# A change to a kernel

A Trainium2 kernel in Tile. Each change is traced through the code before it is run; then its result is given, and at the end why.

## The inputs

From the reference program:

~~~python
D_MODEL = 1024
BATCH = 1
SEQ = 256
DEPTH = 1
N_MEM = 256
HEAD_DIM = 64
FOX_HEADS = D_MODEL // HEAD_DIM
FOX_W = FOX_HEADS * HEAD_DIM
SB_HEADS = D_MODEL // HEAD_DIM
SB_W = SB_HEADS * HEAD_DIM
LRU_W = D_MODEL
LRU_BLOCKS = D_MODEL // HEAD_DIM
LRU_BW = LRU_W // LRU_BLOCKS
LRU_CONV = 4
LRU_C = 8.0
MEM_HEADS = 4
MEM_HD = D_MODEL // MEM_HEADS
MEM_W = MEM_HEADS * MEM_HD
N_BRANCH = 4
BRANCH_W = D_MODEL
D_FF = ((8 * D_MODEL // 3 + 255) // 256) * 256
FFN_CONV = 3
Q_BLOCK = 128
EPS = 1e-6
N_IN = 3 * FOX_W + FOX_HEADS + 2 * LRU_W + 3 * SB_W + MEM_W + N_BRANCH * D_MODEL
DEPTH_2 = 2
GRID_W = 64
CTX_LEN = 256
N_HEADS = 8
N_KV_HEADS = 2
HEAD_DIM_2 = 128
Q_PER_KV = N_HEADS // N_KV_HEADS
ROPE_THETA = 10000.0
GLA_HEADS = 4
GLA_DK = D_MODEL // 2 // GLA_HEADS
GLA_DV = D_MODEL // GLA_HEADS
GLA_RANK = 16
GLA_TAU = 16.0
GLA_CHUNK = 64
CONV_CH = D_MODEL
CONV_WIDTH = 31
D_FF_2 = -(-8 * D_MODEL // (3 * 256)) * 256
ALPHA = (2.0 * DEPTH_2) ** 0.25
def setup_inputs(seed=0):
    out = dict(first_inputs(seed))
    for name, value in second_inputs(seed + 1).items():
        if name != "x":
            out[name + "_2"] = value
    return out
def setup_inputs(seed=0):
    import zlib
    import numpy as np
    out = dict(_drawn_inputs(seed))
    spreads = {}
    factors = {'attn_norm_g': 6.676,
     'mem_norm_g': 8.0,
     'fox_q_norm_g': 8.0,
     'fox_k_norm_g': 8.0,
     'lru_conv_b': 5.65,
     'lru_b_a': 8.0,
     'lru_b_x': 8.0,
     'mem_q_norm_g': 8.0,
     'mem_k_norm_g': 8.0,
     'b_gate': 8.0,
     'ffn_norm_g': 4.93,
     'ffn_conv_b': 8.0,
     'ctx_2': 8.0,
     'c_ctx_2': 8.0,
     'b_ada_2': 6.706,
     'q_norm_2': 8.0,
     'k_norm_2': 8.0,
     'w_att_o_2': 7.4,
     'gla_w_a2_2': 8.0,
     'gla_b_a_2': 8.0,
     'gla_norm_2': 8.0,
     'conv_b_dw_2': 8.0,
     'conv_ln_g_2': 8.0,
     'conv_ln_b_2': 8.0}
    for name, (base, spread) in spreads.items():
        noise = np.random.default_rng([zlib.crc32(name.encode()), seed]).standard_normal(out[name].shape)
        drawn = base * np.exp(spread * noise) if base else spread * noise
        out[name] = jnp.asarray(drawn.astype(out[name].dtype))
    for name, factor in factors.items():
        out[name] = (out[name] * factor).astype(out[name].dtype)
    return out
~~~

## The kernel

This version passes the check below. Parts that the changes do not touch are left out, as marked.

~~~python
import math
from contextlib import ExitStack, contextmanager
from itertools import chain
import numpy as np
import concourse.bass as bass
import concourse.tile as tile
from concourse import mybir
F32 = mybir.dt.float32
F32R = mybir.dt.float32r
I32 = mybir.dt.int32
U8 = mybir.dt.uint8
AF = mybir.ActivationFunctionType
ALU = mybir.AluOpType
AX = mybir.AxisListType
P = 128
D = 1024
T = 256
KT = 8
FT = 22
EPS = 1e-6
ALPHA = 4.0 ** 0.25
# ... lines 22 to 24 left out
for _n, _w in (("foxq", D), ("foxk", D), ("foxv", D), ("foxf", 16), ("lrux", D), ("lrug", D),
               ("sbq", D), ("sbk", D), ("sbv", D), ("memq", D), ("gates", 4 * D)):
    C1[_n] = (_o, _o + _w)
    _o += _w
C2 = {}
_o = 0
for _n, _w in (("k", 256), ("v", 256), ("kg", 512), ("vg", D), ("glr", 32), ("q", D), ("qg", 512),
# ... lines 32 to 39 stand in the diff
         ("foxq", "F", 8), ("foxk", "F", 8), ("foxv", "V", 8),
         ("sbq", "F", 8), ("sbk", "F", 8), ("sbv", "V", 8), ("memq", "F", 8)]
    p += [(f"gb{n}", "F", 16) for n in range(4)]
    p += [("out", "F", 8), ("gu", "F", 2 * FT), ("dn", "D", 24)]
    for l in range(2):
# ... lines 45 to 51 stand in the diff
        o += n
    return pos, o
POS, NUNITS = _plan()
PV = {}
_o = 0
for _n, _w in (("attn_g", 8), ("mem_g", 8), ("bf", 1), ("fqg", 2), ("fkg", 2), ("lcw", 32), ("lcb", 8), ("lba", 8),
               ("lbx", 8), ("lam", 8), ("mqg", 2), ("mkg", 2), ("bgate", 32), ("ffn_g", 8), ("fcw", 66), ("fcb", 22),
               *[(f"{n}{l}", w) for l in range(2) for n, w in (
                   ("qn", 1), ("kn", 1), ("gn", 2), ("dw", 248), ("dwb", 8), ("clg", 8), ("clb", 8),
                   ("l1g", 8), ("l1b", 8), ("l2g", 8), ("l2b", 8), ("bada", 48))],
               ("c", 16)):
    PV[_n] = (_o, _o + _w)
    _o += _w
# ... lines 65 to 71 stand in the diff
CB = {}
_o = 0
for _n, _w in (("b64", P), ("nT", P), ("nones", P), ("cmask", T), ("smask", P), ("samask", P)):
    CB[_n] = (_o, _o + _w)
    _o += _w
NCB = _o
def _consts():
    c = np.zeros((P, NCC), np.float32)
    c1 = np.zeros((P, NCB), np.float32)
    i = np.arange(P)
    def put(n, v):
        d, t = (c, CC) if n in CC else (c1, CB)
        d[:, t[n][0]:t[n][1]] = v
    put("ident", np.eye(P))
# ... lines 86 to 92 stand in the diff
    put("smask", (i[:, None] < i[None]).astype(np.float32))
    put("samask", np.where(i[:, None] < i[None], 0.0, -BIG))
    t = np.arange(T)
    inv = 10000.0 ** (-np.arange(0, 64, 2, dtype=np.float32) / np.float32(64))
    inv = inv.astype(np.float32)
    ang = np.concatenate([(t // 64).astype(np.float32)[:, None] * inv, (t % 64).astype(np.float32)[:, None] * inv], -1)
    co, si = np.cos(ang).T, np.sin(ang).T
    put("cosx", np.concatenate([co, co], 0))
    put("sinx", np.concatenate([-si, si], 0))
    g = np.zeros((P, len(LEVELS), P), np.float32)
    for n, s in enumerate(LEVELS):
# ... lines 104 to 108 left out
def _pack(x):
    ws = np.zeros((NUNITS, P, 1024), np.float32)
    def f(m):
        return m.reshape(KT, P, m.shape[1] // P, P).transpose(2, 1, 0, 3)
    def putf(name, m):
        u = f(m)
        ws[POS[name]:POS[name] + len(u)] = u.reshape(len(u), P, 1024)
    def putpair(name, a, b):
        u = np.stack([f(a), f(b)], 1)
        u = u.reshape(-1, P, 1024)
        ws[POS[name]:POS[name] + len(u)] = u
    def putv(name, m):
# ... lines 121 to 137 stand in the diff
    putv("memv", wk[:, D:])
    for n in ("lrux", "lrug", "foxq", "foxk", "sbq", "sbk", "memq"):
        putf(n, w[:, slice(*C1[n])])
    for n in ("foxv", "sbv"):
        putv(n, w[:, slice(*C1[n])])
    g = w[:, slice(*C1["gates"])]
    for n in range(4):
        putpair(f"gb{n}", g[:, n * D:(n + 1) * D], x["w_branch"][0, n])
# ... lines 146 to 152 stand in the diff
        def col(n):
            return w[:, slice(*C2[n])]
        def per_head(m):
            return m.reshape(D, -1, P)[:, :, order].reshape(D, -1)
# ... lines 157 to 161 left out
        putv(f"vg{l}", col("vg"))
        gl = np.zeros((D, P), np.float32)
# ... lines 164 to 166 left out
        glu = col("glu")
        putpair(f"glu{l}", glu[:, D:], glu[:, :D])
        ga = col("gates")
        for n, o in enumerate(("w_att_o_2", "w_gla_o_2", "w_conv_o_2")):
# ... lines 171 to 177 stand in the diff
        v = v.reshape(-1, P).T
        a, b = PV[n]
        pv[:, a:a + v.shape[1]] = v
    vec("attn_g", x["attn_norm_g"][0])
    vec("mem_g", x["mem_norm_g"][0])
    pv[:16, PV["bf"][0]] = x["b_forget"][0]
    for n, k in (("fqg", "fox_q_norm_g"), ("fkg", "fox_k_norm_g")):
        pv[:64, PV[n][0]] = x[k][0]
        pv[64:, PV[n][0] + 1] = x[k][0]
# ... lines 187 to 210 left out
    cc = np.stack([x["c_2"][0].reshape(KT, P), x["c_ctx_2"].reshape(KT, P)], -1)
    pv[:, PV["c"][0]:PV["c"][1]] = cc.transpose(1, 0, 2).reshape(P, 16)
    wl = np.zeros((P, 2, KT, P), np.float32)
# ... lines 214 to 217 left out
    wff = x["w_in"][0][:, slice(*C1["foxf"])].reshape(KT, P, 16).transpose(1, 0, 2)
# ... lines 219 to 225 left out
    tok = np.stack([fm(x["x"][0]), fm(x["mem"][0]), fm(x["ctx_2"][0])])
# ... lines 227 to 231 left out
def run(*gens):
    for g in gens:
        for _ in g:
            pass
def step(g, n):
    for _ in range(n):
        if next(g, g) is g:
            return False
    return True
def weave(*parts):
    live = list(parts)
    while live:
        live = [(g, n) for g, n in live if step(g, n)]
# ... lines 245 to 255 left out
class Builder:
    AHEAD = 2
    def __init__(self, tc, a, ctx, order=None):
        self.tc, self.nc, self.a, self.ctx = tc, tc.nc, a, ctx
        self.n_lo = 0
        self.lo_pool = (3, 5)
        self.order, self.asked, self.ready = order, [], []
        self.n_ready = 0
# ... lines 264 to 269 stand in the diff
        self.stp = ep(name="stp", bufs=1, space=bass.MemoryType.PSUM)
    def act(self, out, in_, f=AF.Copy, **k):
        return self.nc.scalar.activation(out, in_, f, **k)
    def tt(self, out, a, b, op, eng=None):
        return (eng or self.nc.vector).tensor_tensor(out=out, in0=a, in1=b, op=op)
    def stt(self, out, a, s, b, op0, op1):
        return self.nc.vector.scalar_tensor_tensor(out=out, in0=a, scalar=s, in1=b, op0=op0, op1=op1)
# ... lines 277 to 279 left out
    def mm(self, out, l, r, start=True, stop=True, **k):
# ... lines 281 to 290 left out
    def cst(self, n):
        if n in CC:
            return self.cc[:, slice(*CC[n])]
        return self.cb[:, slice(*CB[n])]
    @contextmanager
    def pool(self, name, side=None):
        kw = {} if side is None else {"side": side}
        with self.tc.tile_pool(name=name, bufs=1, reuse_waits="tile", **kw) as p:
            yield p
    @contextmanager
    def phase(self, name, t1=6, t2=6, t4=0):
        old = getattr(self, "tmp", None)
        with self.pool(name) as p:
            self.tmp = (p, {"t1": t1, "t2": t2, "t4": t4})
            yield p
        self.tmp = old
    def t(self, name, w=T, rows=P):
        p, bufs = self.tmp
        tag = "t1" if w <= T else "t2" if w <= 512 else "t4"
        return p.tile([rows, w], F32, tag=tag, name=name, bufs=bufs[tag])
# ... lines 311 to 316 left out
    def split(self, src, hi, lo, eng=None):
        self.act(hi, src)
        self.tt(lo, src, hi.bitcast(F32), ALU.subtract, eng or self.lo_eng())
# ... lines 320 to 322 left out
    def unit(self, idx, n=1024):
        if self.order is None:
            self.asked.append((idx, n))
            return Null(), Null()
        assert self.order[len(self.asked)] == (idx, n)
        self.asked.append((idx, n))
        while self.n_ready < min(len(self.asked) + self.AHEAD, len(self.order)):
            self.ready.append(self.load(*self.order[self.n_ready]))
            self.n_ready += 1
        return self.ready.pop(0)
    def load(self, idx, n):
        raw = self.wp.tile([P, 1024], F32, tag="raw", name="raw", bufs=3)
# ... lines 335 to 340 left out
    def mm3(self, o, w, x, nk, xk, first=True, last=True):
        hi, lo = w
        xh, xl = x
        c = lambda t, k: t[:, k * P:(k + 1) * P]
        for k in range(nk):
            self.mm(o, c(hi, k), xh(xk + k), start=first and k == 0, stop=False)
        for k in range(nk):
            self.mm(o, c(hi, k), xl(xk + k), start=False, stop=False)
        for k in range(nk):
            self.mm(o, c(lo, k), xh(xk + k), start=False, stop=last and k == nk - 1)
    def pair(self, name, i, h, n=2):
        hh, hl = h
        ps = self.mmp.tile([P, 512], F32, tag="mm", name="mm")
# ... lines 354 to 357 left out
    def proj_pair(self, name, ft, ha, hb, N):
        out = []
        ps = None
        for j, (hh, hl) in enumerate((ha, hb)):
            if N == 512 or j == 0:
                ps = self.mmp.tile([P, 512], F32, tag="mm", name="mm")
            o = ps[:, :N] if N == 512 else ps[:, j * N:(j + 1) * N]
            w = self.unit(POS[name] + 2 * ft + j)
            self.mm3(o, w, (lambda k, hh=hh: hh[:, k], lambda k, hl=hl: hl[:, k]), KT, 0)
            out.append(o)
        return out
    def tok(self, name, c, h):
        hh, hl = h
        w = [self.unit(POS[name] + 2 * c + j) for j in range(2)]
        ps = self.mmp.tile([P, 512], F32, tag="mm", name="mm")
        for t in range(2):
            n = 0
            for x, part in ((hh, 0), (hl, 0), (hh, 1)):
                for k in range(KT):
                    wk = w[k // 4][part][:, (k % 4) * T:(k % 4 + 1) * T]
                    self.mm(ps[:, t * T:(t + 1) * T], x[:, k, t * P:(t + 1) * P], wk, start=n == 0, stop=n == 23)
                    n += 1
        return ps.rearrange("p (t c) -> p t c", t=2)
    def rsqrt(self, ps, w, n):
        v, r, t = self.t("nv", w), self.t("nr", w), self.t("nt", w)
        self.ts(v, ps, 1.0 / n, EPS, ALU.mult, ALU.add)
        self.ts(r.bitcast(I32), v.bitcast(I32), -0.5, float(0x5F377000), ALU.mult, ALU.add)
        for c in (1.5009, 1.5000006):
            self.tt(t, r, r, ALU.mult)
            self.stt(t, t, -0.5, v, ALU.mult, ALU.mult)
# ... lines 388 to 394 stand in the diff
        ps = self.st()[:, :T]
        self.mm(ps, self.ones(), s)
        return ps
    def total_sq(self, x):
        ps = self.st()[:, :T]
        for f in range(0, KT, 4):
# ... lines 401 to 403 left out
            self.tt(a, a, b, ALU.add)
            for j in range(2):
                self.mm(ps, self.ones(), a[:, j * T:(j + 1) * T], start=f + j == 0, stop=f + j == 5)
        return ps
    def rms_h(self, x, g, hh, hl):
        r = self.rsqrt(self.total_sq(x), T, D)
        for f in range(KT):
            t = self.t("ht")
            self.stt(t, x[:, f], self.pvc(g, f), r, ALU.mult, ALU.mult)
            self.split(t, hh[:, f], hl[:, f])
# ... lines 414 to 417 left out
    def modulate(self, x, xc, sc, sh, hh, hl):
        r = self.ln_core(x, xc)
        for f in range(KT):
            t = self.t("ht")
            self.stt(t, xc[:, f], sc[:, f:f + 1], r, ALU.mult, ALU.mult)
            self.act(hh[:, f], t, AF.Identity, bias=sh[:, f:f + 1])
            self.stt(hl[:, f], t, sh[:, f:f + 1], hh[:, f].bitcast(F32), ALU.add, ALU.subtract)
    def post(self, z, g, b):
        r = self.ln_core(z, z)
        for f in range(KT):
            t = self.t("ht")
            self.stt(t, z[:, f], self.pvc(g, f), r, ALU.mult, ALU.mult)
            self.act(z[:, f], t, AF.Identity, bias=self.pvc(b, f))
    def attend(self, q, segs, vt, nd, evac):
        nk = len(segs) * T
        nkt = nk // P
        prs = []
        for qt in range(2):
# ... lines 436 to 442 left out
            self.act(pr[:, :nk], ps[:, :nk], AF.Exp, bias=nm, accum_out=sm)
            self.nc.vector.reciprocal(rs, sm)
            self.ts(pr[:, :nk], pr[:, :nk], rs, None, ALU.mult)
            prs.append(pr)
        pts = []
        for i in range(0, nkt, 2):
            ps = self.ps("pt")
            for kt in range(i, i + 2):
                for qt in range(2):
                    o = (kt - i) * T + qt * P
                    self.nc.tensor.transpose(ps[:, o:o + P], prs[qt][:, kt * P:(kt + 1) * P], self.cst("ident"))
            pt = self.t("ptsb", 512)
            (self.act if i == 0 else self.nc.vector.tensor_copy)(pt, ps)
            pts.append(pt)
        ov = self.ps("av")
        for d in range(nd):
            for kt in range(nkt):
# ... lines 460 to 498 stand in the diff
            weave((fox, 2), (self.branch(1, h, yl, acc, False), 1))
            ys = newy()
            stick = self.stick(h, ys, bp)
            step(stick, 3)
            bf = self.branch(0, h, yf, acc, False)
            weave((stick, 3), (bf, 1))
            run(bf)
            run(self.branch(2, h, ys, acc, False))
            mx = newy()
# ... lines 508 to 518 stand in the diff
                self.act(gp[:, 2:], pg)
                c = self.t("cv")
                w = lambda i: self.pvc("fcw", i * FT + ft)
                self.ts(c, gp[:, 0:T], w(0), self.pvc("fcb", ft), ALU.mult, ALU.add)
                self.stt(c, gp[:, 1:1 + T], w(1), c, ALU.mult, ALU.add)
# ... lines 524 to 530 stand in the diff
        for f in range(KT):
            self.act(mx[0][:, f], acc[:, f], scale=0.5)
            self.stt(mx[1][:, f], acc[:, f], 0.5, mx[0][:, f].bitcast(F32), ALU.mult, ALU.subtract)
    def gated(self, name, ft, h, y, acc, first, bias):
        pg, py = self.proj_pair(name, ft, h, y, T)
        t = self.t("gt")
        self.act(t, pg, AF.Tanh, bias=bias, scale=0.5)
        if first:
            self.stt(acc[:, ft], t, 1.0, py, ALU.add, ALU.mult)
        else:
            self.stt(t, t, 1.0, py, ALU.add, ALU.mult)
            self.tt(acc[:, ft], acc[:, ft], t, ALU.add, self.nc.gpsimd)
    def branch(self, n, h, y, acc, first):
        for ft in range(KT):
            self.gated(f"gb{n}", ft, h, y, acc, first, self.hbg[:, n * 8 + ft:n * 8 + ft + 1])
            yield
    def mem_kv(self, mh, mk, mv):
        for f in range(0, KT, 2):
            self.mem_norm(self.pair("memk", f, mh), mk[:, f:f + 2], self.pvs("mkg"))
            yield
            self.act(mv[:, :, f * P:f * P + T], self.tok("memv", f // 2, mh))
            yield
    def mem(self, h, mk, mv, y):
        for f in range(0, KT, 2):
            mq = self.t("mq", 512).rearrange("p (f n) -> p f n", n=T)
            self.mem_norm(self.pair("memq", f, h), mq, self.mqg)
            self.attend([mq[:, 0], mq[:, 1]], [[mk[:, f], mk[:, f + 1]]],
                        lambda kt, d: mv[:, kt, (f + d) * P:(f + d + 1) * P], 2,
                        lambda ov: [self.psplit(ov[:, d * T:(d + 1) * T], y[0][:, f + d], y[1][:, f + d])
                                    for d in range(2)])
            yield
    def mem_norm(self, ps, out, g):
        raw, sq = self.t("hraw", 512), self.t("hsq", 512)
# ... lines 564 to 571 left out
    def lru(self, h, y, bp):
        nc = self.nc
        for f in range(0, KT, 2):
            ps = self.pair("lrux", f, h)
            xc = bp.tile([P, 2, T], F32, tag="xc", name="xc", bufs=2)
# ... lines 577 to 598 left out
    def lru_tile(self, f, xc, ga, y):
        nc = self.nc
        ps = self.ps("lr")
# ... lines 602 to 608 left out
        self.act(av, nl, AF.Exp, scale=-1.0)
# ... lines 610 to 613 left out
        self.tt(ix, ix, th, ALU.mult)
        nc.vector.tensor_tensor_scan(out=th, data0=av, data1=ix, initial=0.0, op0=ALU.mult, op1=ALU.add)
        self.stt(th, th, 0.25, ga, ALU.mult, ALU.mult)
        self.split(th, y[0][:, f], y[1][:, f])
    def fox(self, h, y, bp):
        nc = self.nc
        ps = self.st()
        wf = self.wff
        n = 0
        for x, w in ((h[0], wf[0]), (h[1], wf[0]), (h[0], wf[1])):
            for k in range(KT):
                self.mm(ps[:16, :T], w[:, k * 16:(k + 1) * 16], x[:, k], start=n == 0, stop=n == 23)
                n += 1
        z, e = self.t("fz", rows=16), self.t("fe", rows=16)
        ncf = bp.tile([16, T], F32, tag="ncf", name="ncf")
        self.act(z, ps[:16, :T], AF.Identity, bias=self.pvc("bf")[:16])
# ... lines 630 to 636 stand in the diff
        def norm(ps, tag, g):
            raw, sq = self.t("hraw", 512), self.t("hsq", 512)
            self.act(raw, ps)
            self.act(sq, ps, AF.Square)
            st = self.st()
            self.mm(st, self.cst("b64"), sq)
            r = self.rsqrt(st, 512, 64)
            out = [bp.tile([P, 2, T], F32, tag=f"{tag}{i}", name=f"{tag}{i}", bufs=2) for i in range(2)]
            for i in range(2):
                self.stt(flat(out[i]), raw, g[:, i:i + 1], r, ALU.mult, ALU.mult)
            return out
        spare = (64, 0)
        for f in range(0, KT, 2):
            qz = norm(self.pair("foxq", f, h), "qz", self.fqg)
            for i, row in enumerate(spare):
                nc.gpsimd.memset(qz[i][row:row + 1], 1.0)
            yield
# ... lines 654 to 682 left out
                nc.tensor.transpose(pt[:, o:o + P], s[:, c:c + P], self.cst("ident"))
# ... lines 684 to 688 left out
        self.act(out, out, AF.Exp, scale=-1.0)
# ... lines 690 to 701 left out
    def stick(self, h, y, bp):
        nc = self.nc
        for f in range(0, KT, 2):
# ... lines 705 to 714 left out
            for j in range(2):
                pts = [self.stick_head(qz[half][:, j], k[:, j]) for half in range(2)]
                self.av_pair(y, f + j, v, j, pts)
                yield
    def stick_head(self, q, k):
# ... lines 720 to 722 left out
        self.mm(z[:, :T], k[:, :P], q)
        self.mm(z[:, T:384], k[:, P:], q[:, P:], start=False, skip_group_check=True)
        e = self.t("se", 384)
        self.softplus_abs(e, z[:, :384])
        self.stt(e, z[:, :384], 0.0, e, ALU.max, ALU.add)
        self.tt(dg(e), dg(e), self.cst("smask").unsqueeze(1).to_broadcast([P, 2, P]), ALU.mult, nc.gpsimd)
        kw = dict(start=False, stop=True, skip_group_check=True)
        self.mm(z[:, :T], self.cst("nT"), e[:, :T], **kw)
        self.mm(z[:, P:T], self.cst("nones"), e[:, T:384], **kw)
        self.mm(z[:, T:384], self.cst("nT"), e[:, T:384], **kw)
        w = self.t("sw", 384)
        self.tt(dg(w), dg(z[:, :384]), self.cst("samask").unsqueeze(1).to_broadcast([P, 2, P]), ALU.add)
# ... lines 735 to 778 stand in the diff
                if k < KT - 1:
                    yield
            s = self.cp.tile([P, T], F32, tag="adas", name="adas")
            self.act(s, ps[:, :T])
            pt = ps[:, T:]
            for b in range(2):
                nc.tensor.transpose(pt[:, b * P:(b + 1) * P], s[:, b * P:(b + 1) * P], self.cst("ident"))
            for v in range(2):
                src = pt.rearrange("p (b j c) -> p j b c", b=2, j=4)[:, :, :, v]
                o = PV[f"bada{l}"][0] + g * 8
                self.tt(out[v][:, g * 8:(g + 1) * 8].rearrange("p (j b) -> p j b", b=2), src,
                        self.pv[:, o:o + 8].rearrange("p (j b) -> p j b", b=2), ALU.add)
# ... lines 791 to 793 left out
            yield
    def qk_norm(self, ps, out, g):
        raw, sq = self.t("hraw", 512), self.t("hsq", 512)
# ... lines 797 to 809 left out
    def gla_in(self, l, h, bp, with_q):
# ... lines 811 to 813 left out
        vg = [None, None]
# ... lines 815 to 822 left out
        def pair(hp):
# ... lines 824 to 829 left out
            vg[hp] = bp.tile([P, 2, 512], F32, tag="vg", name="vg", bufs=2)
# ... lines 831 to 834 left out
    def kv_in(self, l, h, bp, tag=""):
# ... lines 836 to 838 left out
        self.act(vt, self.tok(f"v{l}", 0, h))
        return kt, vt
    def gates_cum(self, glr, hp):
        nc = self.nc
        cum = self.t("cum", 1024).rearrange("p (d h n) -> p d h n", d=2, h=2)
        for d in range(2):
            ps = self.ps("gz")
            for i in range(2):
                hd = 2 * hp + i
                self.mm(ps[:, i * T:(i + 1) * T], self.w2[:, d, hd * P:(hd + 1) * P], glr)
            e = self.t("ge", 512)
            self.softplus_abs(e, ps)
            self.stt(e, ps, 0.0, e, ALU.min, ALU.subtract)
            for i in range(2):
# ... lines 853 to 859 stand in the diff
        nc = self.nc
        cum = self.gates_cum(glr, hp)
        yield
        if new_S is not None:
            self.gla_state(hp, qk, vg, cum, new_S)
            yield
        qkp = qk[:, 2 * hp:2 * hp + 2]
# ... lines 867 to 869 left out
        for li, sz in enumerate(LEVELS):
            nb = T // (2 * sz)
            F = self.t("gF", 1024).rearrange("p (h w n) -> p h w n", h=2, w=2)
            for i in range(2):
                v = lambda t: t.rearrange("p (b two s) -> p b two s", two=2, s=sz)
                B, C, FQ, FK = v(cum[:, 0, i]), v(cum[:, 1, i]), v(F[:, i, 0]), v(F[:, i, 1])
# ... lines 876 to 896 left out
        ps = self.ps("ga").rearrange("p (h b n) -> p h b n", h=2, n=P)
# ... lines 898 to 933 left out
    def gla_state(self, hp, qk, vg, cum, S):
# ... lines 935 to 938 left out
        self.act(w, w, AF.Exp, scale=1.0 / 16.0)
        for d in range(2):
            self.tt(w[:, d], w[:, d], qk[:, 2 * hp:2 * hp + 2, 1], ALU.mult)
        for i in range(2):
            hd = 2 * hp + i
            pt = self.ps("gt")
            for d in range(2):
                for jt in range(2):
                    c = (2 * d + jt) * P
                    nc.tensor.transpose(pt[:, c:c + P], w[:, d, i, jt * P:(jt + 1) * P], self.cst("ident"))
            kt = self.t("gkt", 512)
            self.act(kt, pt)
            ps = self.ps("gs").rearrange("p (d n) -> p d n", d=2)
            for d in range(2):
                for jt in range(2):
                    c = (2 * d + jt) * P
# ... lines 955 to 965 stand in the diff
                     for c in "hl")
    def ctx_memory(self, l, h, bp, keep):
        qk, vg, glr, gates, pairs = self.gla_in(l, h, bp, False)
        S = keep.tile([P, 2, 4, T], F32, tag="ct", name="S")
        run(gates, pairs[0])
        cum = self.gates_cum(glr, 0)
        self.gla_state(0, qk, vg, cum, S)
        run(pairs[1])
        cum = self.gates_cum(glr, 1)
        self.gla_state(1, qk, vg, cum, S)
        kt, vt = self.kv_in(l, h, keep)
        return kt, vt, S
    def attention(self, l, h, y, kt, vt, mem, bp):
        nd = 1
        for f in range(0, KT, 2):
            q = bp.tile([P, 2, T], F32, tag="q", name="q", bufs=2)
# ... lines 982 to 993 left out
        for ft, yp in enumerate(yps):
# ... lines 995 to 1002 left out
    def glu(self, l, h, yps):
        nc = self.nc
        for ft, yp in enumerate(yps):
            pg, pa = self.proj_pair(f"glu{l}", ft, h, h, T)
            t = self.t("gt")
            self.act(t, pg, AF.Tanh, scale=0.5)
            nc.gpsimd.memset(yp[:, :15], 0.0)
            nc.gpsimd.memset(yp[:, 15 + T:], 0.0)
            self.stt(yp[:, 15:15 + T], t, 1.0, pa, ALU.add, ALU.mult)
            yield
    def mix(self, l, h, x, ada, mem, bp, keep, then=None):
        nc = self.nc
        self.act(x, x, scale=ALPHA)
        qk, vg, glr, gates, pairs = self.gla_in(l, h, bp, True)
        S = mem[2] if mem else None
        new_S = None if mem else keep.tile([P, 2, 4, T], F32, tag="S", name="S")
        gla = [self.gla_pair(l, hp, qk, vg, glr, S, new_S) for hp in range(2)]
        run(gates)
        kt, vt = self.kv_in(l, h, bp if mem else keep, "x" if mem else "")
        if mem:
            self.rope(kt)
# ... lines 1024 to 1031 stand in the diff
                yield
        att = self.attention(l, h, ya, kt, vt, mem, bp)
        conv = self.conv(l, yps, ca)
        side = chain(pairs[0], self.glu(l, h, yps), pairs[1])
        step(att, 1)
        for i in range(16):
            step(att, 1)
            step(side, 1)
            if i >= 4:
                step(gla[0], 1)
# ... lines 1042 to 1047 stand in the diff
            step(g0, 1)
            step(conv, 2)
        run(gla[1], g0)
        yg = newy()
        for f in range(0, KT, 2):
# ... lines 1053 to 1055 left out
            for j in range(2):
                sj = s[:, j * T:(j + 1) * T]
                self.tt(sj, sj, qk[:, f // 2, j], ALU.mult, nc.gpsimd)
                self.split(sj, yg[0][:, f + j], yg[1][:, f + j])
            step(conv, 2)
        g1 = gated(1, yg)
        step(g1, 3)
        run(conv)
        yc = newy()
        r = self.ln_core(ca, ca)
        for f in range(KT):
            t = self.t("ht")
            self.stt(t, ca[:, f], self.pvc(f"clg{l}", f), r, ALU.mult, ALU.mult)
            self.act(t, t, AF.Silu, bias=self.pvc(f"clb{l}", f))
            self.split(t, yc[0][:, f], yc[1][:, f])
        run(g1, gated(2, yc))
# ... lines 1072 to 1074 left out
        self.halve(acc, mx)
        for f in range(0, KT, 2):
            ps = self.pair(f"out{l}", f, mx)
            for j in range(2):
                self.stt(x[:, f + j], ps[:, j * T:(j + 1) * T], ada[:, 16 + f + j:17 + f + j], x[:, f + j],
# ... lines 1080 to 1119 stand in the diff
            self.ts(t, self.pvs(n), 0.5, None, ALU.mult)
        self.spl, e = c("spl", 8), c("spe", 8)
        self.softplus_abs(e, self.pvs("lam"))
        self.ts(self.spl, self.pvs("lam"), 0.0, None, ALU.min)
        self.tt(self.spl, e, self.spl, ALU.subtract)
        self.ts(self.spl, self.spl, 4.0, None, ALU.mult)
        self.fqg = c("fqgs", 2)
        self.ts(self.fqg, self.pvs("fqg"), 0.125, None, ALU.mult)
        self.mqg = c("mqgs", 2)
        self.ts(self.mqg, self.pvs("mqg"), 1.0 / 16.0, None, ALU.mult)
        self.qns = c("qns", 2)
        for l in range(2):
            self.ts(self.qns[:, l:l + 1], self.pvc(f"qn{l}"), P ** -0.5, None, ALU.mult)
        self.hm = c("hm", 2)
        nc.gpsimd.memset(self.hm, 0.0)
        nc.gpsimd.memset(self.hm[:64, 0:1], 0.125)
        nc.gpsimd.memset(self.hm[64:, 1:2], 0.125)
        for l in range(2):
            self.ts(self.pvs(f"dw{l}"), self.pvs(f"dw{l}"), 0.5, None, ALU.mult)
        self.sc = cp.tile([P, KT, 32], F32, tag="sc", name="sc")
        nc.gpsimd.memset(self.sc, 0.0)
        self.act(self.sc[:, :, 0:2], self.pvs("c").rearrange("p (k v) -> p k v", v=2), AF.Silu)
class Tiles:
    def __init__(self, t):
        self.t = t
    def __getitem__(self, i):
        return self.t[i[1]][(i[0],) + i[2:]]
def program(tc, a, out, stage, order):
    nc = tc.nc
    with ExitStack() as ctx:
        b = Builder(tc, a, ctx, order)
# ... lines 1151 to 1184 stand in the diff
def build(tc, a, out, stage="all"):
    order = program(Null(), Null(), Null(), stage, None)
    program(tc, a, out, stage, order)
def kernel(**inputs):
    import concourse.bacc as _bacc
    from concourse.bass_utils import run_bass_kernel_spmd as _run
# ... lines 1191 to 1199 left out
    return np.ascontiguousarray(got.transpose(2, 1, 0).reshape(1, T, D))
~~~

## The check

Each version is built for the chip and then run in the instruction-level simulator with its race detector on. The run must end, and the outputs must be finite and agree with the reference within bounds. A version can fail by a data race, a semaphore race, a deadlock, NaN or inf, wrong values, a read of memory that it has not written, or a refusal by the build. The simulator fills memory that was never written with NaN and refuses most reads of bytes that still belong to an earlier tile. Tile gives a tile its slot at its first write; tiles of one tag take their slots in the order in which the code first writes them, while other ready work may be reordered; a deadlock over slots is found when the kernel is built. The race detector takes semaphore waits and drains, with what follows from them, as order. Queue order serves between TensorE's matmuls and transposes, except in the row-tile case below; on another engine it does not order a compute instruction's write after an earlier compute instruction's read, whatever the distance. It also counts as data races, when nothing orders them, two engines on one PSUM bank and 32-partition quadrant, reads included; two matmuls from different row tiles of one tiling mode into one bank and quadrant; and two Pool instructions in which different Q7 cores both read or both write the same 16 partitions, the cores being counted from each operand's start partition. A wait on an engine's compute instruction covers its earlier compute instructions. Most reads of SBUF or PSUM bytes last written under another tensor's name are refused, padding included.

## Change 1, to the kernel above

~~~diff
--- before.py
+++ after.py
@@ -32,8 +32,7 @@
                ("r", D), ("glu", 2 * D), ("gates", 3 * D)):
     C2[_n] = (_o, _o + _w)
     _o += _w
-HALVES = ((6, 5), (6, 5))
-WHOLE = ((8, 8, 6),)
+CHUNKS = (8, 8, 6)
 LEVELS = (128, 64, 32, 16, 8, 4, 2, 1)
 def _plan():
     p = [("memk", "F", 8), ("memv", "V", 8), ("lrux", "F", 8), ("lrug", "F", 8),
@@ -45,7 +44,7 @@
         p += [(f"k{l}", "F", 2), (f"v{l}", "V", 2), (f"kg{l}", "F", 4), (f"vg{l}", "V", 8), (f"glr{l}", "F", 1),
               (f"q{l}", "F", 8), (f"qg{l}", "F", 4), (f"r{l}", "F", 8), (f"glu{l}", "F", 16)]
         p += [(f"gb{n}_{l}", "F", 16) for n in range(3)]
-        p += [(f"out{l}", "F", 8), (f"gu{l}", "F", 2 * FT), (f"dn{l}", "D", 32 if l == 0 else 24)]
+        p += [(f"out{l}", "F", 8), (f"gu{l}", "F", 2 * FT), (f"dn{l}", "D", 24)]
     pos, o = {}, 0
     for name, _, n in p:
         pos[name] = o
@@ -65,7 +64,7 @@
 NPV = _o
 CC = {}
 _o = 0
-for _n, _w in (("ident", P), ("ones", T), ("cosx", T), ("sinx", T)):
+for _n, _w in (("ident", P), ("cosx", T), ("sinx", T)):
     CC[_n] = (_o, _o + _w)
     _o += _w
 NCC = _o
@@ -86,7 +85,6 @@
     put("b64", i[:, None] // 64 == i[None] // 64)
     put("nT", -(i[:, None] >= i[None]).astype(np.float32))
     put("nones", -1.0)
-    put("ones", 1.0)
     m = np.zeros((P, T), np.float32)
     m[:, P:] = np.where(i[None] <= i[:, None], 0.0, -BIG)
     put("cmask", m)
@@ -121,17 +119,15 @@
         n = m.shape[1] // T
         u = m.reshape(2, 4, P, n, T).transpose(3, 0, 2, 1, 4).reshape(2 * n, P, 1024)
         ws[POS[name]:POS[name] + len(u)] = u
-    def putd(name, m, sets):
-        o, k0 = POS[name], 0
-        for chunks in sets:
-            for ft in range(KT):
-                k = k0
-                for n in chunks:
-                    blk = m[k * P:(k + n) * P, ft * P:(ft + 1) * P]
-                    ws[o, :, :n * P] = blk.reshape(n, P, P).transpose(1, 0, 2).reshape(P, n * P)
-                    k += n
-                    o += 1
-            k0 += sum(chunks)
+    def putd(name, m):
+        o = POS[name]
+        for ft in range(KT):
+            k = 0
+            for n in CHUNKS:
+                blk = m[k * P:(k + n) * P, ft * P:(ft + 1) * P]
+                ws[o, :, :n * P] = blk.reshape(n, P, P).transpose(1, 0, 2).reshape(P, n * P)
+                k += n
+                o += 1
     w = x["w_in"][0]
     wk = x["w_mem_kv"][0]
     putf("memk", wk[:, :D])
@@ -146,7 +142,7 @@
     putf("out", x["w_out"][0])
     up = x["w_up"][0]
     putpair("gu", up[:, :FT * P], up[:, FT * P:])
-    putd("dn", x["w_down"][0], WHOLE)
+    putd("dn", x["w_down"][0])
     order = np.concatenate([np.arange(0, P, 2), np.arange(1, P, 2)])
     for l in range(2):
         w = x["w_in_2"][l]
@@ -171,7 +167,7 @@
             putpair(f"gb{n}_{l}", ga[:, n * D:(n + 1) * D], x[o][l])
         putf(f"out{l}", x["w_out_2"][l])
         putpair(f"gu{l}", x["w_ff_gate_2"][l], x["w_ff_up_2"][l])
-        putd(f"dn{l}", x["w_ff_down_2"][l], HALVES if l == 0 else WHOLE)
+        putd(f"dn{l}", x["w_ff_down_2"][l])
     wa = x["w_ada_2"].reshape(2, KT, P, 6, 1024).transpose(0, 3, 1, 2, 4).reshape(96, P, 1024)
     pv = np.zeros((P, NPV), np.float32)
     def vec(n, v):
@@ -264,6 +260,12 @@
         ep = lambda **k: ctx.enter_context(tc.tile_pool(**k))
         self.cp = ep(name="cp", bufs=1)
         self.wp = ep(name="wp", bufs=3)
+        cp = self.cp
+        self.cc = cp.tile([P, NCC], F32, tag="cc", name="cc")
+        self.pv = cp.tile([P, NPV], F32, tag="pv", name="pv")
+        self.gm = cp.tile([P, len(LEVELS), P], U8, tag="gm", name="gm")
+        self.ones_t = cp.tile([P, T], F32, tag="ones", name="ones")
+        self.nc.gpsimd.memset(self.ones_t, 1.0)
         self.mmp = ep(name="mmp", bufs=3, space=bass.MemoryType.PSUM)
         self.adp = ep(name="adp", bufs=1, space=bass.MemoryType.PSUM)
         self.atp = ep(name="atp", bufs=3, space=bass.MemoryType.PSUM)
@@ -388,7 +390,7 @@
             self.stt(r, t, c, r, ALU.add, ALU.mult)
         return r
     def ones(self):
-        return self.cst("ones")[:, :P]
+        return self.ones_t[:, :P]
     def total(self, x):
         s = self.t("fsum")
         self.nc.vector.tensor_reduce(out=s, in_=x.rearrange("p f n -> p n f"), axis=AX.X, op=ALU.add)
@@ -460,39 +462,50 @@
                 self.mm(ov[:, d * T:(d + 1) * T], vt(kt, d), pts[kt // 2][:, kt % 2 * T:kt % 2 * T + T], start=kt == 0,
                         stop=kt == nkt - 1)
         evac(ov)
-    def block1(self, xt, fill):
+    def block1(self, xt, ct):
         nc = self.nc
         with self.pool("b1") as bp, self.phase("b1t", t1=7, t2=7):
-            hh = bp.tile([P, KT, T], F32R, tag="hh", name="hh")
-            hl = bp.tile([P, KT, T], F32R, tag="hl", name="hl")
-            h = (hh, hl)
             def newy():
                 return tuple(Tiles([bp.tile([P, T], F32R, tag="y" + c, name="y" + c, bufs=16) for _ in range(KT)])
                              for c in "hl")
-            self.cb = bp.tile([P, NCB], F32, tag="cb", name="cb")
             memt = bp.tile([P, KT, T], F32, tag="acc", name="memt")
-            nc.sync.dma_start(memt, self.a["tok"][1])
+            for i in range(0, KT, 2):
+                nc.sync.dma_start(memt[:, i:i + 2], self.a["tok"][1, :, i:i + 2])
+            nc.sync.dma_start(self.pv, self.a["pv"])
             mh = newy()
             self.rms_h(memt, "mem_g", *mh)
-            self.rms_h(xt, "attn_g", hh, hl)
+            mk = bp.tile([P, KT, T], F32, tag="mk", name="mk")
+            mv = bp.tile([P, 2, D], F32, tag="mv", name="mv")
+            kv = self.mem_kv(mh, mk, mv)
+            step(kv, 1)
+            nc.sync.dma_start(xt, self.a["tok"][0])
+            h = self.new_h()
+            self.rms_h(xt, "attn_g", *h)
+            self.setup()
+            self.cb = bp.tile([P, NCB], F32, tag="cb", name="cb")
+            nc.sync.dma_start(self.cb, self.a["cst1"])
             wr = self.t("wfr", P)
-            nc.scalar.dma_start(self.cb, self.a["cst1"])
-            nc.scalar.dma_start(wr, self.a["wff"].rearrange("p k c -> p (k c)"))
+            nc.sync.dma_start(wr, self.a["wff"].rearrange("p k c -> p (k c)"))
             self.wff = [bp.tile([P, P], F32R, tag=f"wff{q}", name=f"wff{q}") for q in "hl"]
             self.split(wr, *self.wff, eng=nc.vector)
-            mk = bp.tile([P, KT, T], F32, tag="mk", name="mk")
-            mv = bp.tile([P, 2, D], F32, tag="mv", name="mv")
-            run(self.mem_kv(mh, mk, mv))
+            run(kv)
+            nc.sync.dma_start(ct, self.a["tok"][2])
             acc = bp.tile([P, KT, T], F32, tag="acc", name="acc")
             ym = newy()
-            mem = self.mem(h, mk, mv, ym)
-            run(mem)
+            run(self.mem(h, mk, mv, ym))
             self.wl = bp.tile([P, 2, KT, P], F32, tag="mk", name="wl")
-            nc.scalar.dma_start(self.wl, self.a["wl"])
+            nc.sync.dma_start(self.wl, self.a["wl"])
+            gf = bp.tile([P, len(LEVELS), P], F32, tag="mv", name="gf")
+            nc.sync.dma_start(gf, self.a["gm"])
+            nc.vector.tensor_copy(self.gm, gf)
             yl = newy()
             lru = self.lru(h, yl, bp)
             step(lru, 1)
-            weave((self.branch(3, h, ym, acc, True), 1), (lru, 1))
+            b3 = self.branch(3, h, ym, acc, True)
+            for _ in range(8):
+                step(b3, 1)
+                step(lru, 1)
+            run(b3, lru)
             yf = newy()
             fox = self.fox(h, yf, bp)
             step(fox, 3)
@@ -508,11 +521,9 @@
             self.halve(acc, mx)
             for f in range(0, KT, 2):
                 self.residual(xt, self.pair("out", f, mx), f)
-        with self.pool("b1f") as bp, self.phase("b1ft", t1=10, t2=4):
-            hh = bp.tile([P, KT, T], F32R, tag="hh", name="hh")
-            hl = bp.tile([P, KT, T], F32R, tag="hl", name="hl")
-            self.rms_h(xt, "ffn_g", hh, hl)
-            step(fill, 8)
+            h = self.new_h()
+            self.rms_h(xt, "ffn_g", *h)
+        with self.pool("b1f") as bp, self.phase("b1ft", t1=10, t2=6):
             def hidden(ft, pg):
                 gp = bp.tile([P, 2 + T], F32, tag="gp", name="gp", bufs=3)
                 nc.gpsimd.memset(gp[:, :2], 0.0)
@@ -524,7 +535,8 @@
                 self.stt(c, gp[:, 2:2 + T], w(2), c, ALU.mult, ALU.add)
                 self.act(c, c, AF.Silu)
                 return c
-            self.ffn("gu", "dn", (hh, hl), T, WHOLE, hidden, lambda ps, f, si: self.residual(xt, ps, f), bp)
+            self.fp = bp
+            yield from self.ffn("gu", "dn", h, hidden, lambda ps, f: self.residual(xt, ps, f), bp)
     def residual(self, xt, ps, ft):
         self.tt(xt[:, ft:ft + 2], ps.rearrange("p (f n) -> p f n", n=T), xt[:, ft:ft + 2], ALU.add)
     def halve(self, acc, mx):
@@ -630,7 +642,7 @@
         self.softplus_abs(e, z)
         self.ts(z, z, 0.0, None, ALU.min)
         self.tt(e, e, z, ALU.subtract)
-        nc.vector.tensor_tensor_scan(out=ncf, data0=self.cst("ones")[:16], data1=e, initial=0.0, op0=ALU.mult,
+        nc.vector.tensor_tensor_scan(out=ncf, data0=self.ones_t[:16], data1=e, initial=0.0, op0=ALU.mult,
                                      op1=ALU.add)
         cm = self.cst("cmask")
         rows = ((0, P), (P, 384))
@@ -735,44 +747,46 @@
         self.act(dg(w), dg(w), AF.Exp)
         self.act(w[:, P:T], z[:, P:T], AF.Exp)
         return w
-    def ffn(self, gu, dn, h, N, sets, hidden, down, bp):
-        hb = 13 if N == 512 else 22
+    def ffn(self, gu, dn, h, hidden, down, bp):
+        hid = []
+        for ft in range(FT):
+            pg, pu = self.proj_pair(gu, ft, h, h, T)
+            s = hidden(ft, pg)
+            self.tt(s, s, pu, ALU.mult)
+            a = bp.tile([P, T], F32R, tag="hidh", name="hidh", bufs=FT)
+            b = bp.tile([P, T], F32R, tag="hidl", name="hidl", bufs=FT)
+            self.split(s, a, b)
+            hid.append((a, b))
+            yield
         base = POS[dn]
-        ft = 0
-        for si, chunks in enumerate(sets):
-            nk = sum(chunks)
-            hid = []
-            for _ in range(nk):
-                pg, pu = self.proj_pair(gu, ft, h, h, N)
-                s = hidden(ft, pg)
-                self.tt(s, s, pu, ALU.mult)
-                a = bp.tile([P, N], F32R, tag="hidh", name="hidh", bufs=hb)
-                b = bp.tile([P, N], F32R, tag="hidl", name="hidl", bufs=hb)
-                self.split(s, a, b)
-                hid.append((a, b))
-                ft += 1
-            g = 512 // N
-            for f in range(0, KT, g):
-                ps = self.mmp.tile([P, 512], F32, tag="mm", name="mm")
-                for j in range(g):
-                    k = 0
-                    for ci, n in enumerate(chunks):
-                        w = self.unit(base, n * P)
-                        base += 1
-                        self.mm3(ps[:, j * N:(j + 1) * N], w, (lambda q: hid[q][0], lambda q: hid[q][1]), n, k,
-                                 first=ci == 0, last=ci == len(chunks) - 1)
-                        k += n
-                down(ps, f, si)
+        for f in range(0, KT, 2):
+            ps = self.mmp.tile([P, 512], F32, tag="mm", name="mm")
+            for j in range(2):
+                k = 0
+                for n in CHUNKS:
+                    w = self.unit(base, n * P)
+                    base += 1
+                    self.mm3(ps[:, j * T:(j + 1) * T], w, (lambda q: hid[q][0], lambda q: hid[q][1]), n, k,
+                             first=k == 0, last=k + n == FT)
+                    k += n
+            down(ps, f)
+            yield
     def ada(self, l):
         out = [self.cp.tile([P, 48], F32, tag=f"ada{l}{v}", name=f"ada{l}{v}") for v in range(2)]
         return out, self.ada_steps(l, out)
     def ada_steps(self, l, out):
         nc = self.nc
+        raws = []
+        n = 0
         for g in range(6):
             ps = self.adp.tile([P, 512], F32, tag="ad", name="ad")
             for k in range(KT):
-                raw = self.wp.tile([P, 1024], F32, tag="raw", name="wada", bufs=3)
-                nc.sync.dma_start(raw, self.a["wa"][l * 48 + g * KT + k])
+                while len(raws) < 4 and n < self.span:
+                    raw = self.fp.tile([P, 1024], F32, tag="wada", name="wada", bufs=4)
+                    nc.sync.dma_start(raw, self.a["wa"][l * 48 + n])
+                    raws.append(raw)
+                    n += 1
+                raw = raws.pop(0)
                 for j in range(4):
                     self.mm(ps[j * 32:(j + 1) * 32, :T], self.sc[:, k], raw[:, j * T:(j + 1) * T], start=k == 0,
                             stop=k == KT - 1)
@@ -853,7 +867,7 @@
                 o, a = cum[:, d, i], e[:, i * T:(i + 1) * T]
                 if d:
                     o, a = o[:, ::-1], a[:, ::-1]
-                nc.vector.tensor_tensor_scan(out=o, data0=self.cst("ones"), data1=a, initial=0.0, op0=ALU.mult,
+                nc.vector.tensor_tensor_scan(out=o, data0=self.ones_t, data1=a, initial=0.0, op0=ALU.mult,
                                              op1=ALU.add)
         return cum
     def gla_pair(self, l, hp, qk, vg, glr, S, new_S):
@@ -955,11 +969,12 @@
                     self.mm(ps[:, d], kt[:, c:c + P], vg[hp][:, jt, i * T:(i + 1) * T], start=jt == 0,
                             stop=jt == 1)
             self.act(S[:, :, hd], ps)
-    def new_h(self, bp):
-        return tuple(bp.tile([P, KT, T], F32R, tag="h" + c, name="h" + c) for c in "hl")
-    def modulated(self, x, ada, bp, h):
-        xc = bp.tile([P, KT, T], F32, tag="D", name="xc")
-        self.modulate(x, xc, ada[:, 8:16], ada[:, 0:8], *h)
+    def new_h(self, pool=None):
+        return tuple((pool or self.hp).tile([P, KT, T], F32R, tag="h" + c, name="h" + c) for c in "hl")
+    def modulated(self, x, ada, j, h=None):
+        h = h or self.new_h()
+        xc = self.hp.tile([P, KT, T], F32, tag="D", name="xc")
+        self.modulate(x, xc, ada[:, j * 8 + 8:j * 8 + 16], ada[:, j * 8:j * 8 + 8], *h)
         return h
     def new_y(self, bp):
         return tuple(Tiles([bp.tile([P, T], F32R, tag="y" + c, name="y" + c, bufs=12) for _ in range(KT)])
@@ -1024,8 +1039,8 @@
         yps = [bp.tile([P, T + 30], F32, tag="yp", name="yp", bufs=8) for _ in range(KT)]
         newy = lambda: self.new_y(bp)
         ya = newy()
-        ca = bp.tile([P, KT, T], F32, tag="D", name="ca")
-        acc = bp.tile([P, KT, T], F32, tag="acc", name="acc")
+        ca = self.hp.tile([P, KT, T], F32, tag="D", name="ca")
+        acc = None
         def gated(n, y):
             for ft in range(KT):
                 self.gated(f"gb{n}_{l}", ft, h, y, acc, n == 0, 0.0)
@@ -1042,6 +1057,12 @@
             if i >= 6:
                 step(conv, 1)
         run(att, side, gla[0])
+        acc = bp.tile([P, 4, T], F32, tag="vg", name="acc", bufs=2)
+        acc = [acc[:, f] for f in range(4)]
+        for _ in range(2):
+            a = bp.tile([P, 2, T], F32, tag="q", name="acc", bufs=2)
+            acc += [a[:, 0], a[:, 1]]
+        acc = Tiles(acc)
         g0 = gated(0, ya)
         for _ in range(8):
             step(gla[1], 2)
@@ -1080,40 +1101,20 @@
                          ALU.mult, ALU.add)
         self.post(x, f"l1g{l}", f"l1b{l}")
         return kt, vt, new_S
-    def layer_ffn(self, l, xs, mods, bp, fill):
-        ns = len(xs)
-        N = ns * T
-        hh = bp.tile([P, KT, N], F32R, tag="hh", name="hh")
-        hl = bp.tile([P, KT, N], F32R, tag="hl", name="hl")
-        for s in range(ns):
-            c = slice(s * T, (s + 1) * T)
-            xc = bp.tile([P, KT, T], F32, tag="xc", name="xc", bufs=ns)
-            self.modulate(xs[s], xc, mods[s][:, 32:40], mods[s][:, 24:32], hh[:, :, c], hl[:, :, c])
-            self.act(xs[s], xs[s], scale=ALPHA)
-        fill()
+    def layer_ffn(self, l, h, x, ada, bp):
+        self.act(x, x, scale=ALPHA)
         def hidden(ft, pg):
-            t = self.t("cv", N)
+            t = self.t("cv")
             self.act(t, pg, AF.Silu)
             return t
-        def down(ps, f, si):
+        def down(ps, f):
             for j in range(2):
-                fi, s = (f + j, 0) if N == T else (f, j)
-                self.stt(xs[s][:, fi], ps[:, j * T:(j + 1) * T], mods[s][:, 40 + fi:41 + fi], xs[s][:, fi],
+                self.stt(x[:, f + j], ps[:, j * T:(j + 1) * T], ada[:, 40 + f + j:41 + f + j], x[:, f + j],
                          ALU.mult, ALU.add)
-        self.ffn(f"gu{l}", f"dn{l}", (hh, hl), N, HALVES if l == 0 else WHOLE, hidden, down, bp)
-    def setup(self, xt, ct):
+        return self.ffn(f"gu{l}", f"dn{l}", h, hidden, down, bp)
+    def setup(self):
         nc, cp = self.nc, self.cp
-        self.cc = cp.tile([P, NCC], F32, tag="cc", name="cc")
-        self.pv = cp.tile([P, NPV], F32, tag="pv", name="pv")
-        nc.scalar.dma_start(self.pv, self.a["pv"])
-        nc.scalar.dma_start(self.cc, self.a["cst"])
-        nc.sync.dma_start(xt, self.a["tok"][0])
-        nc.scalar.dma_start(ct, self.a["tok"][2])
-        self.gm = cp.tile([P, len(LEVELS), P], U8, tag="gm", name="gm")
-        with self.pool("gmf") as p:
-            gf = p.tile([P, len(LEVELS), P], F32, tag="gf", name="gf")
-            nc.scalar.dma_start(gf, self.a["gm"])
-            nc.vector.tensor_copy(self.gm, gf)
+        nc.sync.dma_start(self.cc, self.a["cst"])
         c = lambda n, w: cp.tile([P, w], F32, tag=n, name=n)
         self.hbg, self.hba, self.hbx = c("hbg", 32), c("hba", 8), c("hbx", 8)
         for t, n in ((self.hbg, "bgate"), (self.hba, "lba"), (self.hbx, "lbx")):
@@ -1151,34 +1152,54 @@
         rp = ctx.enter_context(b.pool("xp", "right"))
         xt = rp.tile([P, KT, T], F32, tag="xt", name="xt")
         ct = rp.tile([P, KT, T], F32, tag="ct", name="ct")
-        b.setup(xt, ct)
-        ada0, fill0 = b.ada(0)
-        ada1, fill1 = b.ada(1)
-        if stage in ("all", "b1"):
-            b.block1(xt, fill0)
+        b.hp = ctx.enter_context(b.pool("hp"))
+        (ax0, ac0), fill0 = b.ada(0)
+        (ax1, ac1), fill1 = b.ada(1)
+        ffn = b.block1(xt, ct)
+        b.span = 48
+        for i in range(16):
+            step(ffn, 1)
+            step(fill0, 3)
+        run(fill0)
+        step(ffn, 6)
+        if stage == "all":
+            h = b.modulated(ct, ac0, 0)
+        run(ffn)
         if stage == "b1":
             nc.sync.dma_start(out, xt)
             return b.asked
-        run(fill0)
-        with b.pool("m0") as bp, b.phase("m0t", t1=5, t2=6, t4=3):
-            h = b.modulated(ct, ada0[1], bp, b.new_h(bp))
-            nxt = []
-            mem = b.mix(0, h, ct, ada0[1], None, bp, bp,
-                        lambda: nxt.append(b.modulated(xt, ada0[0], bp, b.new_h(bp))))
-            b.mix(0, nxt[0], xt, ada0[0], mem, bp, bp)
-        with b.pool("f0") as bp, b.phase("f0t", t1=7, t2=4):
-            b.layer_ffn(0, [ct, xt], [ada0[1], ada0[0]], bp, lambda: step(fill1, 24))
-        with b.pool("m1") as bp, b.phase("m1t", t1=5, t2=6, t4=3):
-            b.post(ct, "l2g0", "l2b0")
-            hc = b.modulated(ct, ada1[1], bp, b.new_y(bp))
-            step(fill1, 8)
-            b.post(xt, "l2g0", "l2b0")
-            h = b.modulated(xt, ada1[0], bp, b.new_h(bp))
-            mem = b.ctx_memory(1, hc, bp, rp)
-            step(fill1, 8)
-            b.mix(1, h, xt, ada1[0], mem, bp, bp)
-        with b.pool("f1") as bp, b.phase("f1t", t1=7, t2=4):
-            b.layer_ffn(1, [xt], [ada1[0]], bp, lambda: run(fill1))
+        nxt = []
+        with b.pool("m0") as bp, b.phase("m0t", t1=7, t2=8, t4=3):
+            mem = b.mix(0, h, ct, ac0, None, bp, bp, lambda: nxt.append(b.modulated(xt, ax0, 0)))
+            b.mix(0, nxt[0], xt, ax0, mem, bp, bp, lambda: nxt.append(b.modulated(ct, ac0, 24 // 8)))
+        with b.pool("h2") as h2:
+            with b.pool("f0") as bp, b.phase("f0t", t1=10, t2=6):
+                b.fp = bp
+                b.span = 32
+                ffn = b.layer_ffn(0, nxt[1], ct, ac0, bp)
+                for i in range(FT):
+                    step(ffn, 1)
+                    step(fill1, 1)
+                h = b.modulated(xt, ax0, 3)
+                run(ffn)
+                b.post(ct, "l2g0", "l2b0")
+                hc = b.modulated(ct, ac1, 0, b.new_h(h2))
+                ffn = b.layer_ffn(0, h, xt, ax0, bp)
+                for i in range(10):
+                    step(ffn, 1)
+                    step(fill1, 1)
+                run(ffn)
+                b.post(xt, "l2g0", "l2b0")
+                h = b.modulated(xt, ax1, 0)
+            with b.pool("m1") as bp, b.phase("m1t", t1=7, t2=8, t4=3):
+                mem = b.ctx_memory(1, hc, bp, rp)
+                b.mix(1, h, xt, ax1, mem, bp, bp)
+                h = b.modulated(xt, ax1, 3)
+        with b.pool("f1") as bp, b.phase("f1t", t1=10, t2=6):
+            b.fp = bp
+            b.span = 48
+            run(fill1)
+            run(b.layer_ffn(1, h, xt, ax1, bp))
             b.post(xt, "l2g1", "l2b1")
         nc.sync.dma_start(out, xt)
         return b.asked
~~~

### Trace

1. The diff, hunk by hunk.
- `CHUNKS` replaces `HALVES`/`WHOLE`; `dn0` shrinks from 32 to 24 units; `putd` loses its sets.
- `ones` leaves `CC` and becomes `ones_t`, memset on Pool in `__init__`; `cc`, `pv` and `gm` are allocated there too.
- `block1` becomes a generator. Its loads move to the sync queue, `h` comes from pool `hp`, `gf` uses tag `mv`, and `wl` keeps tag `mk`.
- `ffn` becomes a generator with N = 256 only.
- `ada_steps` prefetches into tag `wada` (4 slots) of `self.fp`, bounded by `self.span`.
- `new_h`/`modulated` use `hp` tags `hh`, `hl` and `D`; `mix` puts `ca` on `D` and `acc` on tags `vg` and `q`.
- `layer_ffn` returns a generator for one stream, and `setup` loses its loads.
- `program` gets a new schedule of `ffn`, `fill0`, `fill1` and `modulated`.

2. Down-weight units. Three chunks for each of 8 output tiles give 24 units, and 8+8+6 = 22 = `FT`. `putd` walks `ft`, then chunk. `ffn` walks `f`, `j`, then chunk, with `base` rising by one each time, so the orders agree. `first=k == 0` holds for the first chunk only, and `last=k + n == FT` holds at 16+6. The two halves of `ps` form successive groups: the j=0 group ends before j=1 starts, so the second start flag breaks no open sum. This closes.

3. Are `ones_t`, `pv` and `cc` written before their first read? `memset(self.ones_t, 1.0)` covers all T columns and precedes `block1`. The scans read `[:16]` and the full width; `ones()` reads `[:, :P]`. `pv` is loaded before `rms_h(memt, ...)`. `setup()` writes `cc` before the first `cst("ident")` shown, in `attend`, and before `sc` is read in `ada_steps`. The body of `mem_norm` is left out, but the same `ones()` and `pvs` serve it. This closes on the printed lines.

4. Reused tags in `block1`. `memt` and `acc` share `acc`: `memt` is last read by its `rms_h`, and `acc` is first written in branch 3. `wl` (2·8·128 = 2048 floats) follows `mk` (8·256 = 2048). `gf` (1024 floats) follows `mv` (2048) and is issued after `run(self.mem(...))`. Each later tile is written after the last reader of the earlier one in code order, so Tile's release wait can be met.

5. `acc` in `mix`. The `vg` acc is [P,4,256], 4 KiB, equal to [P,2,512]. It is first written by `g0`, after `run(att, side, gla[0])`, so the slot of `vg[0]` can be released while `gla[1]` goes on with `vg[1]`. The two `q` tiles come after all four attention `q` tiles. `Tiles` maps `acc[:, ft]` to tile `ft`, and `gated` closes over the name, which is bound before `gated(0, ya)` runs. No slot cycle appears.

6. `hp` tags with one slot. In `block1`, 16+6 = 22 steps of `ffn` issue all 22 hidden tiles before `modulated(ct, ac0, 0)` rewrites `hh`/`hl`. In `f0`, 22 steps come before `modulated(xt, ax0, 3)`. For the second stream, `run(ffn)` comes before `modulated(xt, ax1, 0)`. `hc` lives in `h2`. The old `h` is out of use each time.

7. The `wada` slots. On the first trip of `ada_steps`, the while loop loads units 0 to 3, and unit 0 is popped and multiplied. The second trip has three left and loads unit 4 into the slot of unit 0, whose matmuls are already issued. A middle trip is the same. For `fill0`, span 48 and 16·3 = 48 steps consume everything. `fp` is set before the first `step(fill0, 3)`, because the first `step(ffn, 1)` passes `self.fp = bp`. For `fill1`, span 32 keeps any load from outliving `f0`: after 32 pops `raws` is empty, and the next load uses the pool of `f1`.

8. Which columns of `ada` exist after those 32 steps? Each group `g` has seven yields from `if k < KT - 1` and one at its end, eight in all. It writes `out[v][:, g * 8:(g + 1) * 8]` in its last step. In `f0`, `for i in range(FT)` gives 22 steps and `range(10)` gives 10, together 32. So groups 0 to 3 are finished, columns 0 to 31. `modulated(ct, ac1, 0, ...)` reads columns 0:16 after 22 steps, when groups 0 and 1 are done at step 16. `modulated(xt, ax1, 0)` reads the same columns of `ax1`. `mix` reads 16:24, written at step 24. These three close.

9. Then `m1` ends with `h = b.modulated(xt, ax1, 3)`. Inside, `ada[:, j * 8 + 8:j * 8 + 16]` with j = 3 is columns 32:40, the scale, and `ada[:, j * 8:j * 8 + 8]` is 24:32, the shift. Columns 32:40 are group 4, units 32 to 39. Does another line advance `fill1` first? `fill1` is a local of `program`; its only uses are the 22 and 10 steps and the `run(fill1)` in `f1`, which comes after `m1`. `ctx_memory` and `mix` are not given it. The span of 32 also rules out unit 32 being loaded in `f0`. The text before the change stepped 24+8+8 = 40 before the layer-1 FFN modulate, exactly through group 4.

10. Could Tile move the later write ahead of the read? It tracks the read as preceding a later write (a WAR edge), so group 4 stays behind `modulated`. `modulate` does `self.stt(t, xc[:, f], sc[:, f:f + 1], r, ...)` with `sc` columns that no instruction has written. The tile is in `cp`, which stays open to the end, and no earlier tile is shown on those bytes. The read therefore meets never-written memory, which the simulator holds as NaN, on every schedule.

11. Layer 0 for comparison: `run(fill0)` ends before every use of `ac0`/`ax0`, and `24 // 8` is 3, so columns 24:40 are present. The `f1` FFN reads 40:48 after `run(fill1)`. Only the layer-1 FFN scale is early.

12. Space. `m1` gains `h2` (16 KiB) and larger t1/t2 counts (2+4 KiB) and drops the separate 8 KiB `acc`. Several tiles of `m1` and the unit loader are in lines left out, so no total can be formed. This stays a risk of a refusal by the build, not a finding.

13. Weighing. The early read in step 9 is certain on every schedule; space is only possible. The forecast is a read of never-written columns 32:40 of `ax1`, with NaN as what it would carry onward if the read itself were let through.

Verdict before the run: it reads memory that it has not written, or goes out of bounds (chance of passing: 4 in 100).

### Result

The version read memory that it had not written, or went out of bounds.

~~~text
RuntimeError: Attempt to read data for sbuf tensor ada10_88 (id: 14) accessed memory that's uninitialized
~~~

## Trying a fix

Step 9 found this fault. The message names ada10, layer 1 stream 0, which is `ax1`; its columns 32:40 are group 4, units 32 to 39. A repair has to finish 40 steps of `fill1` before `m1`; the span of 32 has to rise with them so that their loads exist.

~~~diff
--- before.py
+++ after.py
@@ -1176,5 +1176,5 @@
             with b.pool("f0") as bp, b.phase("f0t", t1=10, t2=6):
                 b.fp = bp
-                b.span = 32
+                b.span = 40
                 ffn = b.layer_ffn(0, nxt[1], ct, ac0, bp)
                 for i in range(FT):
@@ -1186,5 +1186,5 @@
                 hc = b.modulated(ct, ac1, 0, b.new_h(h2))
                 ffn = b.layer_ffn(0, h, xt, ax0, bp)
-                for i in range(10):
+                for i in range(18):
                     step(ffn, 1)
                     step(fill1, 1)
~~~

22 and 18 steps make 40, five whole groups, so columns 0 to 39 are written before `m1`. The span of 40 leaves `raws` empty when `f0` closes, and `run(fill1)` supplies columns 40:48 in `f1`. The second `ffn` has 30 yields, enough for 18 steps. No tile or slot is added, so space is unchanged. What remains is a fault behind this read, in the layer-1 feed-forward part, or a race reported only at the end. Chance of passing: 88 in 100.

The patched version passed the check.

The run confirms that the fault is gone and that nothing behind it was refused; the patched version was not run on a chip. The patch cures it: group 4 is written before the read. It moves eight steps from `f1` into `f0`. "The second `ffn` has 30 yields" is false: 22 and 4 make 26, enough for 18. "A repair has to finish 40 steps" before `m1` is too strong: `modulated(xt, ax1, 3)` could follow `run(fill1)`.

## Why change 1 failed

The deciding rule is the check's ban on reading memory that was never written. Before the change, the kernel stepped `fill1` 24 + 8 + 8 = 40 times before the same modulate, so group 4 was complete.

A chip would be harmed too (not run): by the code, no earlier instruction supplies that scale, so leftover SBUF contents would multiply the normalised input.

The trace in hindsight. Step 9 decided it, on the counts of step 8. Recounted, both hold, as do the 48 steps of `fill0` and the prefetch in step 7. Step 1 is wrong that `setup` loses its loads: it keeps `nc.sync.dma_start(self.cc, self.a["cst"])`, on which step 3 relies. Step 10 names `sc` as the unwritten operand, which fits the tensor that the message names.

The result settles step 12: the version got past the build to a refused read, so space was no obstacle, and the patched version keeps `h2` and the larger counts in `m1`. The refusal also fits step 10, that the later write does not rescue the read. Step 3 rested partly on left-out lines in `mem_norm`, and step 5 on those in `attention` and `gla_pair`; the patched version has those buffers unchanged and passes.

To carry over. When a change moves a consumer or re-counts the steps of a generator that fills a table piecemeal, convert the steps issued before each read into finished columns and compare them with the highest column sliced, scale and shift separately.
